# A change to a kernel

A Trainium2 kernel in Tile. Each change is traced through the code before it is run; then its result is given, and at the end why.

## The inputs

From the reference program:

~~~python
D_MODEL = 1024
BATCH = 1
SEQ = 2048
DEPTH = 1
HEAD_DIM = 64
MIX_WIDTH = D_MODEL
N_MIXERS = 4
HEADS_PER_MIXER = MIX_WIDTH // (N_MIXERS * HEAD_DIM)
GROUP_WIDTH = HEADS_PER_MIXER * HEAD_DIM
N_HEADS_TOTAL = N_MIXERS * HEADS_PER_MIXER
QUERY_BLOCK = 128
NUM_BUCKETS = 32
REL_MAX_DIST = 2048
DILATED_CONFIGS = ((128, 1), (512, 4), (2048, 16))
SWA_WINDOW = 128
SWA_KV_HEADS = HEADS_PER_MIXER // 2
DIFF_QK_DIM = HEAD_DIM // 2
CMP_LEN = 32
CMP_STRIDE = 16
CMP_HIDDEN = 256
SLC_BLOCK = 64
SLC_TOPK = 16
NSA_WINDOW = 512
NSA_BRANCHES = 3
RMS_EPS = 1e-6
NEG_INF = -1e30
FORCE_SELECT = 1e9
TINY = 1e-30
PROJ_SIZES = (
    GROUP_WIDTH, GROUP_WIDTH, GROUP_WIDTH,
    GROUP_WIDTH, SWA_KV_HEADS * HEAD_DIM, SWA_KV_HEADS * HEAD_DIM,
    GROUP_WIDTH, GROUP_WIDTH, GROUP_WIDTH,
    GROUP_WIDTH, HEAD_DIM, HEAD_DIM, HEAD_DIM, HEAD_DIM, HEAD_DIM, HEAD_DIM,
    HEADS_PER_MIXER * NSA_BRANCHES,
    MIX_WIDTH,
)
PROJ_WIDTH = sum(PROJ_SIZES)
def setup_inputs(seed: int = 0) -> dict:
    key = jax.random.key(seed)
    ks = jax.random.split(key, 15)
    nrm = lambda k, shape, sc: sc * jax.random.normal(k, shape, jnp.float32)
    return {
        'x': nrm(ks[0], (BATCH, SEQ, D_MODEL), 1.0),
        'rel_bias_table': nrm(ks[1], (NUM_BUCKETS, N_HEADS_TOTAL), 0.5),
        'norm_w': 1.0 + nrm(ks[2], (DEPTH, D_MODEL), 0.02),
        'w_in': nrm(ks[3], (DEPTH, D_MODEL, PROJ_WIDTH), D_MODEL ** -0.5),
        'w_out': nrm(ks[4], (DEPTH, MIX_WIDTH, D_MODEL), MIX_WIDTH ** -0.5),
        'qk_gain': 1.0 + nrm(ks[5], (DEPTH, 8, HEAD_DIM), 0.02),
        'qk_gain_diff': 1.0 + nrm(ks[6], (DEPTH, 2, DIFF_QK_DIM), 0.02),
        'attn_sinks': nrm(ks[7], (DEPTH, HEADS_PER_MIXER), 1.0),
        'diff_lambda': nrm(ks[8], (DEPTH, 4, DIFF_QK_DIM), 0.1),
        'diff_subln': 1.0 + nrm(ks[9], (DEPTH, HEAD_DIM), 0.02),
        'cmp_pos': nrm(ks[10], (DEPTH, 2, CMP_LEN, HEAD_DIM), 0.02),
        'cmp_w1': nrm(ks[11], (DEPTH, 2, CMP_LEN * HEAD_DIM, CMP_HIDDEN), (CMP_LEN * HEAD_DIM) ** -0.5),
        'cmp_b1': nrm(ks[12], (DEPTH, 2, CMP_HIDDEN), 0.02),
        'cmp_w2': nrm(ks[13], (DEPTH, 2, CMP_HIDDEN, HEAD_DIM), CMP_HIDDEN ** -0.5),
        'cmp_b2': nrm(ks[14], (DEPTH, 2, HEAD_DIM), 0.02),
    }
def setup_inputs(seed=0):
    import zlib
    import numpy as np
    out = dict(_drawn_inputs(seed))
    spreads = {}
    factors = {'norm_w': 5.385,
     'qk_gain': 8.0,
     'qk_gain_diff': 8.0,
     'attn_sinks': 8.0,
     'diff_lambda': 4.771,
     'diff_subln': 8.0,
     'cmp_pos': 8.0,
     'cmp_b1': 8.0,
     'cmp_b2': 8.0}
    for name, (base, spread) in spreads.items():
        noise = np.random.default_rng([zlib.crc32(name.encode()), seed]).standard_normal(out[name].shape)
        drawn = base * np.exp(spread * noise) if base else spread * noise
        out[name] = __import__('jax').numpy.asarray(drawn.astype(out[name].dtype))
    for name, factor in factors.items():
        out[name] = (out[name] * factor).astype(out[name].dtype)
    return out
~~~

## The kernel

This version passes the check below. Parts that the changes do not touch are left out, as marked.

~~~python
import math
from contextlib import ExitStack
import numpy as np
import concourse.bass as bass
import concourse.tile as tile
from concourse import mybir
from concourse._compat import with_exitstack
from concourse.masks import make_identity
F32 = mybir.dt.float32
F32R = mybir.dt.float32r
BF16 = mybir.dt.bfloat16
AF = mybir.ActivationFunctionType
OP = mybir.AluOpType
AX = mybir.AxisListType
S = 2048
D = 1024
# ... lines 17 to 19 left out
NEG = -1e30
BIG = 1e9
LOW = -3.0e38
# ... lines 23 to 78 left out
    add = np.where(forced, BIG, np.where(j > cur, NEG, 0.0)).astype(np.float32)
    sel = np.ascontiguousarray(add.reshape(NT, 128, 32)[8:].transpose(1, 0, 2))
    return _onehot(), blk, sel
def rev(t, hi, n):
    stop = hi - n
    return t[:, hi:(stop if stop >= 0 else None):-1]
@with_exitstack
def tile_hybrid_heads(ctx, tc, a):
    nc = tc.nc
    PE, V, A, G = nc.tensor, nc.vector, nc.scalar, nc.gpsimd
    sy = nc.sync
    ctx.enter_context(tc.manual_schedule())
    const = ctx.enter_context(tc.tile_pool(name="const", bufs=1))
    dram = ctx.enter_context(tc.tile_pool(name="dram", bufs=1, space=bass.MemoryType.DRAM))
# ... lines 93 to 101 left out
        def add(self, ready, f, split=False):
# ... lines 103 to 108 left out
    INF = 1e18
# ... lines 110 to 117 left out
    def op(eng, ns, after=0.0):
        T[eng] = max(T[eng], after) + ns
        return T[eng] + 120.0
# ... lines 121 to 126 left out
    def mv(dst, src, after=0.0):
        sy.dma_start(dst, src)
        T["SP"] = max(T["SP"], T["PE"], after) + 475.0
        run = 4.0 * min(dst.shape[-1], src.shape[-1])
        T["DMA"] = max(T["DMA"], T["SP"] + 650.0) + 4.0 * math.prod(dst.shape) / run * (4.7 + 0.0456 * run) / 16
        return T["DMA"] + 1900.0
# ... lines 133 to 146 left out
    def defer(ready, f):
        h = Later(ready, f)
        waiting.append(h)
        return h
    def urg():
        return max(urgent[0][0], at("pt"), free("th", 2) if urgent[0][2] else 0.0)
    def soon():
        return min([h.ready for h in waiting if h.f is not None] + [urg() for u in urgent[:1]] + [INF])
# ... lines 155 to 187 left out
    def free(tag, bufs):
        r = released.setdefault(tag, [])
        return r[len(r) - bufs] if len(r) >= bufs else 0.0
    def alloc(tag, bufs):
        r = released.setdefault(tag, [])
        while free(tag, bufs) == INF:
            force()
        t = free(tag, bufs)
        r.append(INF)
        return tag, len(r) - 1, t
    def release(h, t):
        released[h[0]][h[1]] = t
# ... lines 200 to 239 left out
    def drain(everything=False):
        poll()
        while everything and (waiting or urgent) or any(h.f is not None and not h.filler for h in waiting) or not all(u[3] for u in urgent):
            until = soon()
            while T["PE"] < until and fill_need() <= T["PE"]:
# ... lines 245 to 247 left out
    def drive(units, nbuf=3, depth=2, eager=lambda left: False):
# ... lines 249 to 258 left out
        while len(us) < len(units) or steps or tq or pq or cq:
            poll()
            while not steps and len(us) < len(units) and (
# ... lines 262 to 267 left out
            if pq and (not cq or pq[0][1] < len(us[pq[0][0]]["banks"]) - 1):
                k, bi = pq[0]
                r = max(us[k]["pready"].get(bi, INF), us[k].get("values", float)())
# ... lines 271 to 279 left out
            if fn < INF:
# ... lines 281 to 284 left out
            else:
                c = min(cand) if cand else (INF, 9)
# ... lines 287 to 293 left out
            elif c[1] == 1:
# ... lines 295 to 297 left out
                if bi == len(u["banks"]) - 1:
                    u.get("after", lambda: None)()
# ... lines 300 to 315 left out
    def turn_bank(u, bi):
        tr, rows, _ = u["banks"][bi]
        slot = take("pt")
        ps = ps_t.tile([128, 512], F32, name="pt")
        for x, src in enumerate(tr):
            PE.transpose(ps[:rows, x * 128:(x + 1) * 128], src(), ident)
# ... lines 322 to 325 left out
        u["split"][bi] = (ph, pl)
        A.activation(ph[:rows, :n], ps[:rows, :n], AF.Copy)
        e = op("ACT", av(n), e)
        def low():
            V.tensor_tensor(pl[:rows, :n], ps[:rows, :n], ph[:rows, :n], op=OP.subtract)
            e2 = op("DVE", vv(n), e)
            give(slot, e2)
            u["pready"][bi] = e2
        defer(e, low)
    def prods(u, bi):
        ph, pl = u["split"].pop(bi)
        _, rows, pr = u["banks"][bi]
# ... lines 338 to 343 left out
        for lhsT, c0, wd in pr:
            for x in (ph, pl):
                u["k"] += 1
                PE.matmul(u["po"][:, c0:c0 + wd], lhsT=lhsT(), rhs=x[:rows, col:col + wd],
# ... lines 348 to 350 left out
    def unit(pool, s1, banks, n, ready, close):
        return dict(pool=pool, s1=s1, banks=banks, n=n, ready=ready, close=close, split={}, pready={})
    def o_turn(ot, n, dst, wt=None):
        slot = take("pt")
        ps = ps_t.tile([128, 512], F32, name="pt")
# ... lines 356 to 367 left out
        give(slot, e)
        if wt is not None:
            G.tensor_tensor(dst, dst, wt.unsqueeze(2).broadcast_to([128, n, 64]), op=OP.mult)
            e = op("POOL", 147.0 + 1.67 * n * 64, e)
        return e
    def bc_row(src, n):
        return bass.AP(tensor=src.tensor, offset=src.offset, ap=[[0, 128], [1, n]])
# ... lines 375 to 381 stand in the diff
    re = const.tile([128, NT], F32, name="re")
    gains = const.tile([128, 9], F32, name="gains")
# ... lines 384 to 389 stand in the diff
    GROUPS = {"C": [0, 0, 4, 4], "A": [1, 1, 5, 5], "B": [2, 2, 6], "D": [3, 3, 7, None]}
    fvec = dram.tile([16, LB], F32, name="fvec")
    TQ = {g: dram.tile([256, 2, S], F32, name="tq" + g) for g in "CDAB"}
    TK = {g: dram.tile([KROWS[g], 2, S], F32, name="tk" + g) for g in "CDAB"}
    TC = [dram.tile([128, 16, 128], F32, name="tc%d" % i) for i in range(2)]
    VV = {g: dram.tile([S, VAT[g][1] * 128], F32, name="vv" + g) for g in "CDAB"}
    dg_d = dram.tile([S, 12], F32, name="dg_d")
    blk_d = dram.tile([32, S], F32, name="blk_d")
    gate_d = dram.tile([S, D], F32, name="gate_d")
# ... lines 399 to 405 left out
    def raw(t):
# ... lines 407 to 409 left out
        return mv(dst, bass.AP(tensor=v.tensor, offset=v.offset, ap=[[1, 128], [1, width]]))
    def constant_loads(bp):
        mv(gains, a["gains"])
        mv(post, a["cmp_pos"])
        mv(subln, bc_row(a["diff_subln"], 64))
        mv(sink, bc_row(a["attn_sinks"], 4))
        dl = bp.tile([128, 196], F32, name="dl")
        mv(dl[:, :128], bc_row(a["diff_lambda"], 128))
# ... lines 418 to 424 stand in the diff
        V.tensor_tensor(lp, dl4[:, :, 0, :], dl4[:, :, 1, :], op=OP.mult)
# ... lines 426 to 438 stand in the diff
                V.tensor_copy(tp[r, :], tb[r, :])
                if k < i:
                    V.tensor_tensor(tb[r, :], tb[r, :], tp[r, :], op=OP.subtract)
        e = 0.0
        oh = bp.tile([128, LB], BF16, name="oh")
        yield mv(oh, a["onehot"])
        for b0 in range(0, LB, 2048):
            m = min(2048, LB - b0)
            fs = bp.tile([16, 2048], F32, name="fs", bufs=2)
            for c0 in range(0, m, 512):
# ... lines 449 to 452 left out
                PE.matmul(ps[0:16, :n], lhsT=tp, rhs=oh[:, b0 + c0:b0 + c0 + n], start=True, stop=True)
# ... lines 454 to 458 left out
    wb = const.tile([128, 16 * WMAX], F32R, name="wb")
    px = ctx.enter_context(tc.tile_pool(name="px", bufs=2))
    progress = {}
    GORDER = "CDAB"
# ... lines 463 to 483 left out
    def split_soon(n, c):
        xt_ready[n, c] = INF
# ... lines 486 to 491 left out
    def weights(g, first=None):
# ... lines 493 to 495 left out
        for hf in range(2):
            for k in range(KT):
                wready[g, hf, k] = INF
        def load(i, after=0.0):
            hf, k = divmod(i, KT)
            lo, hi = CH[hf]
            if first:
                rw = first.tile([128, 512], F32, name="raw0", bufs=16)
            else:
                rw = px.tile([128, 512], F32, name="raw", bufs=4)
            e = mv(rw[:, :hi - lo], a["w_" + g][k][:, lo:hi], after)
            if (hf, k) in locked:
                parked[hf, k] = (e, lambda: split(i, rw, e))
            else:
                defer(e, lambda: split(i, rw, e))
        def split(i, rw, e):
            hf, k = divmod(i, KT)
            lo, hi = CH[hf]
            h, l = W[k]
            A.activation(h[:, lo:hi], rw[:, :hi - lo], AF.Copy, scale=nw[:, k:k + 1])
            e = op("ACT", av(hi - lo, 1), e)
            def low():
                V.scalar_tensor_tensor(l[:, lo:hi], rw[:, :hi - lo], nw[:, k:k + 1], h[:, lo:hi],
                                       op0=OP.mult, op1=OP.subtract)
                wready[g, hf, k] = op("DVE", vv(hi - lo) + 62.0, e)
                if i + depth < 2 * KT:
                    load(i + depth, wready[g, hf, k])
            defer(e, low)
        return load
    def project(g, first=None):
# ... lines 526 to 533 left out
        after = GORDER[GORDER.index(g) + 1:][:1]
        def row_scale(t):
            xr = first.tile([128, D], F32, name="xr", bufs=2)
            r = mv(xr, a["x"][t * 128:(t + 1) * 128, :])
            def go():
                sq = first.tile([128, D], F32, name="sqx", bufs=1)
                ss = px.tile([128, 2], F32, name="ssx")
                A.activation(sq, xr, AF.Square, accum_out=ss[:, 0:1])
# ... lines 542 to 544 left out
                G.tensor_tensor(rr[:, t:t + 1], ss[:, 0:1], expo[:, 0:1], op=OP.pow)
                op("POOL", 900.0, e)
            return defer(r, go)
        def evac_qk(t, ps, e, st, keep):
# ... lines 549 to 551 left out
            hs = alloc("sq", 1)
# ... lines 553 to 555 left out
            if g == "D":
                A.activation(st[:, nn:512], st[:, nn:512], AF.Copy, scale=rr[:, t:t + 1])
                op("ACT", av(128, 1))
            ss = px.tile([128, 16], F32, name="ss")
            def two():
# ... lines 561 to 563 left out
                e2 = op("DVE", vv(nn), e)
                release(hs, e2)
                V.tensor_scalar(ss[:, :nh], ss[:, :nh], 1.0 / dh, re[:, t:t + 1], op0=OP.mult, op1=OP.add)
                e2 = op("DVE", 130.0)
                G.tensor_tensor(ss[:, :nh], ss[:, :nh], expo[:, :nh], op=OP.pow)
                e3 = op("POOL", 190.0 * nh + 100.0, e2)
# ... lines 570 to 583 left out
        def values(t, ps, lo, e, then):
            rows = slice(t * 128, (t + 1) * 128)
            r1 = rr[:, t:t + 1]
            vp = ps[:, va - lo:ve - lo].rearrange("p (h d) -> p h d", d=64)
            hd = alloc("vst", 2)
# ... lines 589 to 591 left out
            def low():
                V.scalar_tensor_tensor(vs[:, :nv, 64:128], vp, r1, vs[:, :nv, 0:64], op0=OP.mult, op1=OP.subtract)
                e2 = op("DVE", vv(nv * 64) + 62.0, e)
# ... lines 595 to 600 left out
        def gates(t, ps, e):
            rows = slice(t * 128, (t + 1) * 128)
            e0 = max(ve, 512)
            hd = alloc("gst", 2)
            gt = px.tile([128, 420], F32, name="gst")
# ... lines 606 to 615 left out
        def turn(t3, j, gi, keep):
# ... lines 617 to 625 left out
            dst, r0 = TQ[g] if j < 2 else TK[g], j % 2 * 128
            def split(src, gc, e):
                hd = alloc("th", 2)
                th = px.tile([128, 512], F32R, name="th")
                tl = px.tile([128, 512], F32R, name="tl")
                A.activation(th, src, AF.Copy, scale=gc)
                e = op("ACT", av(512, 1), max(e, hd[2]))
                def low():
                    V.scalar_tensor_tensor(tl, src, gc, th, op0=OP.mult, op1=OP.subtract)
                    e2 = op("DVE", vv(512) + 62.0, e)
                    def go():
                        mv(dst[r0:r0 + 128, 0, s4], raw(th))
                        release(hd, mv(dst[r0:r0 + 128, 1, s4], raw(tl)))
                        stored_one("T", g, t3 // 4)
                    defer(e2, go)
                    give(slot, e2)
                defer(e, low)
# ... lines 643 to 645 left out
            def version(v, e):
                hd = alloc("sq", 1)
# ... lines 648 to 653 left out
                def go():
                    p = t3 // 4
                    e2 = mv(TC[v][:, :, p * 32:(p + 1) * 32], xs.rearrange("p (l c) -> p l c", l=16))
# ... lines 657 to 775 left out
    def give_row(h, t):
        rows, i, n = h
# ... lines 778 to 783 left out
    def row_steps(pool, store, qk, H, t, need, done):
        nk = (t + 1) * 128
        st = {}
        steps = []
        def chunk(ci, k0, n):
            if ci == 0:
                st["row"], st["h"] = store.take(nk)
                st["mx"] = pool.tile([128, 4], F32, name="mx", bufs=8)
# ... lines 792 to 801 left out
            if k0 + n == nk:
                nm = pool.tile([128, 1], F32, name="nm", bufs=8)
                V.tensor_reduce(nm, st["mx"][:, :ci + 1], AX.X, OP.max, negate=True)
# ... lines 805 to 823 left out
    def group_c():
      with tc.tile_pool(name="cs", bufs=1) as cs, tc.tile_pool(name="cw", bufs=2) as cw:
        H = cs.tile([128, S], F32, name="H")
# ... lines 827 to 854 left out
        def make(h, t0):
            rows, part, held = {}, {}, {}
            rt = {}
            den = cw.tile([128, 2, 2], F32, name="den", bufs=6)
# ... lines 859 to 914 left out
            def close(ot):
                O = cw.tile([128, 2, 64], F32, name="O")
# ... lines 917 to 921 left out
                def rest():
                    for i in range(2):
                        A.activation(sq, O[:, i], AF.Square, accum_out=ss[:, i:i + 1])
                    e2 = op("ACT", 2 * av(64, 1), e)
# ... lines 926 to 944 left out
    def compress(cm):
# ... lines 946 to 951 left out
        for ti in range(2):
# ... lines 953 to 966 left out
            def load(c):
                rw = cm.tile([128, 512], F32, name="raw", bufs=2)
# ... lines 969 to 976 left out
            for c in range(8):
                rw, e = raws[c]
# ... lines 979 to 1023 left out
        A.activation(sq, kc, AF.Square, accum_out=ss)
# ... lines 1025 to 1032 left out
        st = {}
# ... lines 1034 to 1050 left out
    def group_d():
      with tc.tile_pool(name="dk", bufs=1) as dk:
# ... lines 1053 to 1093 left out
        with tc.tile_pool(name="dq", bufs=1) as dq, tc.tile_pool(name="dw", bufs=2) as dw:
# ... lines 1095 to 1110 left out
            def win_unit(t):
# ... lines 1112 to 1115 left out
                def scores(h, c):
                    if h == 0 and c == 0:
# ... lines 1118 to 1120 left out
                        st["mx"] = dw.tile([128, 4, 2], F32, name="mxw")
                        st["nm"] = dw.tile([128, 4], F32, name="nmw")
                        st["den"] = dw.tile([128, 4], F32, name="denw", bufs=4)
                    if c == 0:
                        st[h] = dw.tile([128, 640], F32, name="pw%d" % h)
                    P = st[h]
# ... lines 1127 to 1137 left out
                    if c == nch - 1:
                        nm = st["nm"][:, h:h + 1]
                        V.tensor_reduce(nm, st["mx"][:, h, :nch], AX.X, OP.max, negate=True)
# ... lines 1141 to 1160 left out
        with tc.tile_pool(name="ds", bufs=1) as ds_:
          selT = ds_.tile([96, 8, 128], BF16, name="selT")
          VS = ds_.tile([128, 16, 128], F32R, name="VSs")
          H = ds_.tile([128, S], F32, name="Hs")
# ... lines 1165 to 1177 left out
          with tc.tile_pool(name="dc", bufs=2) as dw:
# ... lines 1179 to 1193 left out
            def cmp_unit(t):
                n = 32 * ((8 * t + 8 + 31) // 32)
                st = {}
                def scores():
# ... lines 1198 to 1205 left out
                    P = dw.tile([128, 4, 128], F32, name="pc4", bufs=6)
                    mx = dw.tile([128, 4], F32, name="mxc", bufs=8)
                    den = dw.tile([128, 4], F32, name="denc", bufs=8)
# ... lines 1209 to 1224 left out
                    def weights():
                        for h in range(4):
                            A.activation(P[:, h, :n], P[:, h, :n], AF.Exp, bias=mx[:, h:h + 1],
                                         accum_out=den[:, h:h + 1])
# ... lines 1229 to 1231 left out
                    V.tensor_scalar(st["den"], st["den"], 1e-30, None, op0=OP.max)
# ... lines 1233 to 1239 left out
            def choose(t, P, den, n, selc):
# ... lines 1241 to 1243 left out
                V.reciprocal(rd, den)
                e = op("DVE", 100.0)
                for h in range(4):
                    A.activation(pn[:, h, 1:n + 1], P[:, h, :n], AF.Copy, scale=rd[:, h:h + 1])
                e = op("ACT", 4 * av(n, 1), e)
                picked.append(defer(e, lambda: largest(t, n, selc, e)))
            def largest(t, n, selc, e):
# ... lines 1251 to 1262 left out
                V.tensor_scalar(ng, im, -1.5e30, NEG, op0=OP.is_gt, op1=OP.mult)
                e = op("DVE", 3200.0, e)
                def turn_ng():
# ... lines 1266 to 1268 left out
                    e2 = op("PE", 107.0) + 60.0
                    V.tensor_copy(selT[64:96, t - 8, :], pt[0:32, 0:128])
                    give(slot, op("DVE", vv(128), e2))
# ... lines 1272 to 1276 left out
          with tc.tile_pool(name="dx", bufs=2) as dx:
            start("A", before_a(), more)
            PR = Rows([dx.tile([128, S], F32, name="prow%d" % i, bufs=1) for i in range(4)])
            def make(h, t0):
                rows, rt, held = {}, {}, []
                den = dx.tile([128, 2], F32, name="dens", bufs=6)
                def setup():
                    if t0 == 0 and h:
                        tm["l"] = tm["h"] = INF
                        def pieces():
                            tm["l"] = hankel(H[:, 0:512], 12 + h, "full", 512)
                            tm["h"] = hankel(H[:, 512:S], 12 + h, "full", S - 512, 512)
# ... lines 1289 to 1293 left out
                def done(i):
                    def f(row, hr, nm, nk, e):
                        held.append(hr)
                        A.activation(row[:, :nk], row[:, :nk], AF.Exp, bias=nm, accum_out=den[:, i:i + 1])
                        rt[i] = op("ACT", av(nk, 2), e)
                        rows[i] = row
                    return f
                def need():
                    return max(tm["h" if t0 >= 4 else "l"], sready.get((h, t0 // 4 * 4), INF))
                s1 = [(lambda: 0.0, setup)]
                for i in range(2):
                    t = t0 + i
                    qs = [lambda x=x, t=t: Qc[h, t0 // 4 * 4][x][:, (t % 4) * 128:(t % 4 + 1) * 128] for x in range(2)]
                    s1 += row_steps(dx, PR, [(qs[0], KK[0][:, 0]), (qs[1], KK[0][0:96, 1])], H, t, need, done(i))
                def close(ot):
                    ts = slice(t0, t0 + 2)
                    O = dx.tile([128, 2, 64], F32, name="Os", bufs=4)
                    yp = dx.tile([128, 2, 64], F32, name="yps", bufs=4)
                    mv(yp, dv(yp_d)[:, ts, h * 64:h * 64 + 64])
                    V.reciprocal(den, den)
                    V.tensor_tensor(den, den, sg4[:, ts, h, 1], op=OP.mult)
                    op("DVE", 250.0)
                    e = o_turn(ot, 2, O, den)
                    G.tensor_tensor(O, O, yp, op=OP.add)
                    e = op("POOL", 420.0, e)
                    def store():
                        mv(dv(y_d["D"])[:, ts, h * 64:h * 64 + 64], O)
                        dstored[t0] = dstored.get(t0, 0) + 1
                    closing(defer(e + (LATE if (h, t0) != (3, 14) else 0.0), store))
                u = unit(dx, s1, causal_banks(rows, t0, lambda b: VS[:, b, :]), 2,
# ... lines 1324 to 1333 left out
    def qk_load(h, x):
# ... lines 1335 to 1338 left out
        else:
            c = slice((x - 2) // 2 * n, ((x - 2) // 2 + 1) * n)
            aready[h] = mv(raw(k)[x % 2::2, :, c], TK["A"][h * 64:h * 64 + 64, :, c])
    ORDER = [(h, r, q0) for h in range(4) for r in (16, 4) for q0 in range(0, 16, 4)]
    def v_load(n):
        h, r, q0 = ORDER[n]
        hd = alloc("AV", 4)
        t_ = px.tile([128, 4, 128], F32R, name="th" if hd[1] % 2 else "tl")
# ... lines 1347 to 1349 left out
        vready[h, r, q0] = mv(raw(t_), src, hd[2])
        Vs[h, r, q0] = (t_, hd)
        vnext[0] = n + 1
    vnext = [0]
    def v_more():
        while vnext[0] < len(ORDER) and free("AV", 4) < INF:
            v_load(vnext[0])
    def before_a():
        yield lambda: 0.0 if have_all("B") and not any(f[0] == "B" for f in fillers) else INF
# ... lines 1359 to 1363 left out
    def group_ab():
      with tc.tile_pool(name="aw", bufs=2) as aw, tc.tile_pool(name="as", bufs=1) as as_:
        QK.append((as_.tile([128, S], F32R, name="AQ"), KK[0]))
        Hs[ORDER[0][:2]] = KK[1]
        def h_load(h, r):
            H = as_.tile([128, 256], F32, name="AH", bufs=2)
            hankel(H[:, :128 if r == 16 else 256], h, "a%d" % r, 128 if r == 16 else 256)
            Hs[h, r] = H
        def a_unit(r, q0, setup, room, need, source, stats, close):
            nb = 16 // r
            st = {}
            prevs = [1 if (q0 + j) % nb > 0 else 0 for j in range(4)]
            def scores(half):
# ... lines 1377 to 1384 stand in the diff
                    n = 128 * (1 + prevs[j])
                    s0 = (j % 2) * 256
                    for x in range(2):
                        PE.matmul(ps[:, s0:s0 + n], lhsT=qs(j), rhs=ks(x, j, prevs[j]), start=(x == 0), stop=(x == 1))
                        e = op("PE", mm(n) if r == 1 else max(217.0, 0.92 * n)) + 60.0
# ... lines 1390 to 1406 stand in the diff
            jobs = []
            for j in range(4):
                nxt_ = j < 3 and prevs[j + 1]
                jobs.append((j, [(j, prevs[j])] + ([(j + 1, 0)] if nxt_ else [])))
            if prevs[0]:
                jobs.insert(3, (-1, [(0, 0)]))
            packs, cur, used = [], [], 0
# ... lines 1414 to 1421 left out
            for pk in packs:
                tr = [(lambda j=j, b=b: st["P"][:, j, b * 128:(b + 1) * 128]) for vb, cc in pk for j, b in cc]
                banks.append((tr, 128, [((lambda vb=vb: u["v"](vb)), cc[0][0] * 128, 128 * len(cc)) for vb, cc in pk]))
            u = unit(as_, [(room, setup), (need, lambda: scores(0)), (need, lambda: scores(1))], banks, 4,
                     lambda bi: st["e"] if st.get("half") == 2 else None, close)
            return u
        def make_a(n):
# ... lines 1429 to 1432 left out
            def tiles(O):
                return O[:, q0:q0 + 4] if nb == 1 else O[:, q0 // nb::r]
            def setup():
                if h < 3 and 1 <= n % 8 <= 6:
                    qk_load(h + 1, n % 8 - 1)
                if q0 == 0:
                    res[h, r][1] = alloc("AO", 4)
                    res[h, r][0] = aw.tile([128, 16, 66], F32, name="AO", bufs=4)
                if 4 < n < len(ORDER) - 3 and q0 == 4:
                    h_load(*ORDER[n + 3][:2])
                if n == 16:
                    for j in range(4):
                        BH[j] = as_.tile([128, 256], F32, name="BH%d" % j)
                        hankel(BH[j], 4 + j, "b", 256)
                if n == len(ORDER) - 5:
                    for j in range(4):
                        hankel(raw(A1H(j)), j, "a1", 256)
# ... lines 1450 to 1452 left out
            def source():
                Q, K = QK[h % 2]
                def cols(j, i0, n):
                    rho, i = divmod(q0 + j, nb)
                    c0 = rho + r * 128 * (i - i0)
                    return slice(c0, c0 + (n - 1) * r + 1, r)
                return (lambda j: Q[:, cols(j, 0, 128)]), (lambda x, j, p: K[:, x, cols(j, p, 128 * (1 + p))]), Hs[h, r]
            def after():
                release(Vs[h, r, q0][1], T["PE"])
                defer(T["PE"] + 1500.0, v_more)
            def close(ot):
                O, hd = res[h, r][:2]
                e = o_turn(ot, 4, tiles(O)[:, :, 0:64])
# ... lines 1466 to 1469 left out
                def again():
                    e = mv(*reversed(order(o16_d[h], O)))
                    res[h, 16].append(e)
                def back():
                    e = mv(o16_d[h].rearrange("(p r) c -> p r c", r=16), O)
                    defer(e, again)
                def merge():
# ... lines 1477 to 1479 left out
                    V.tensor_tensor(mn, O[:, :, 65], O16[:, :, 65], op=OP.min)
                    V.tensor_tensor(mg[:, 0], mn, O[:, :, 65], op=OP.subtract)
                    V.tensor_tensor(mg[:, 1], mn, O16[:, :, 65], op=OP.subtract)
                    e1 = op("DVE", 250.0, max(e, e16))
                    def one():
                        A.activation(mg, mg, AF.Exp)
                        e2 = op("ACT", av(32), e1)
                        for i, o in enumerate((O, O16)):
                            G.tensor_tensor(o[:, :, 0:65], o[:, :, 0:65],
                                            mg[:, i].unsqueeze(2).broadcast_to([128, 16, 65]), op=OP.mult)
                        G.tensor_tensor(O[:, :, 0:65], O[:, :, 0:65], O16[:, :, 0:65], op=OP.add)
                        G.tensor_copy(O[:, :, 65], mn)
                        e3 = op("POOL", 3 * 1900.0 + 180.0, e2)
                        release(h16, e3)
                        def go():
                            release(hd, mv(*order(oc_d[h], O)))
# ... lines 1496 to 1506 left out
            def room():
                if not have_all("A"):
                    return INF
                return 0.0 if q0 else free("AO", 4)
            u = a_unit(r, q0, setup, room, lambda: max(at("s"), aready[h]), source,
                       lambda: tiles(res[h, r][0]), close)
            u["after"] = after
            u["values"] = lambda: vready.get((h, r, q0), INF)
# ... lines 1515 to 1521 left out
        def a_load(m):
            q0, h = AORDER[m]
            hd, hr = alloc("A1", 2), alloc("AO", 4)
# ... lines 1525 to 1532 left out
            a1ready[m] = mv(raw(Va[:, :n]), dv(VV["A"])[:, lo:q0 + 4, h * 128:(h + 1) * 128])
            AO = aw.tile([128, 16, 66], F32, name="AO", bufs=4)
            R = AO[:, 0:8].rearrange("p (i t) c -> p i t c", i=2)
# ... lines 1536 to 1540 left out
            As[m] = (Q, K, Va, R, hd, hr, e, lo, Y)
        def a_more():
            while (len(As) < len(AORDER) and AORDER[len(As)][1] in merged and free("A1", 2) < INF
                   and free("AO", 4) < INF):
                a_load(len(As))
        def make_a1(m):
            q0, h = AORDER[m]
            def source():
                Q, K, lo = As[m][0], As[m][1], As[m][7]
                return ((lambda j: Q[:, j * 128:(j + 1) * 128]),
                        (lambda x, j, p: K[:, x, (q0 + j - p - lo) * 128:(q0 + j + 1 - lo) * 128]), raw(A1H(h)))
            def close(ot):
                R = As[m][3]
                e = o_turn(ot, 4, R[:, 0, :, 0:64])
                while pend:
                    pend.pop(0).run()
                pend.append(defer(max(e, As[m][6]), lambda: join(m, q0, h, max(e, As[m][6]))))
            def after():
                release(As[m][4], T["PE"])
# ... lines 1560 to 1567 left out
            u = a_unit(1, q0, setup, lambda: 0.0, lambda: max(at("s"), a1ready.get(m, INF)), source,
                       lambda: As[m][3][:, 0], close)
            u["after"] = after
# ... lines 1571 to 1573 left out
        def join(m, q0, h, e):
            R, Y = As[m][3], As[m][8]
            low, den = R[:, :, :, 65], R[:, :, :, 64]
            ms = as_.tile([128, 2, 4], F32, name="amm", bufs=3)
            mn = as_.tile([128, 4], F32, name="amn", bufs=3)
            dd = as_.tile([128, 2, 4], F32, name="add", bufs=3)
# ... lines 1580 to 1582 left out
            def one():
                A.activation(ms, ms, AF.Exp)
                e1 = op("ACT", av(8) + 20.0, e)
                G.tensor_tensor(dd, ms, den, op=OP.mult)
                e1 = op("POOL", 150.0, e1)
                defer(e1, lambda: two(e1))
            def two(e1):
# ... lines 1590 to 1592 left out
                e2 = op("DVE", 450.0, e1)
# ... lines 1594 to 1596 left out
                half = slice(h % 2 * 64, h % 2 * 64 + 64)
                G.tensor_tensor(Y[:, :, half], R[:, 0, :, 0:64], R[:, 1, :, 0:64], op=OP.add)
                e3 = op("POOL", 2 * 580.0 + 690.0, e2)
                def go():
                    e = mv(dv(y_d["A"])[:, q0:q0 + 4, h * 64 - 64:h * 64 + 64], Y)
                    release(As[m - 1][5], e)
                    release(As[m][5], e)
# ... lines 1604 to 1607 left out
            while pend2:
# ... lines 1609 to 1611 left out
        BH = {}
        BORDER = [(g, t0) for t0 in range(0, 16, 2) for g in range(2)]
        def b_load(g, t0):
            hd = alloc("BK", 2)
# ... lines 1616 to 1620 left out
            T["SP"] = max(T["SP"], hd[2])
            load_q(Qb, "B", 2 * g, 2, t0 * 128, 256)
            load_k(Kb[:, :, :n], "B", g * 64, lo * 128, n)
            bready[g, t0] = mv(raw(Vb)[:, :n // 128], dv(VV["B"])[:, lo:t0 + 2, g * 128:(g + 1) * 128])
            Bs[g, t0] = (Kb, Vb, Qb, lo, hd)
        def b_more():
            while len(Bs) < len(BORDER) and free("BK", 2) < INF:
                b_load(*BORDER[len(Bs)])
        blast = []
        def make_b(n):
            g, t0 = BORDER[n]
            st = {}
            def scores(i):
# ... lines 1634 to 1642 stand in the diff
                slot = take("s")
                ps = ps_s.tile([128, 512], F32, name="s")
                for j in range(2):
                    s0 = j * 256
                    for x, kk in enumerate((Kb[:, 0], Kb[:, 1])):
                        PE.matmul(ps[:, s0:s0 + n], lhsT=Qb[:, j, i * 128:(i + 1) * 128],
                                  rhs=kk[:, (t - pv - lo) * 128:(t + 1 - lo) * 128], start=(x == 0), stop=(x == 1))
# ... lines 1650 to 1668 stand in the diff
            for i in range(2):
                pv = 1 if t0 + i > 0 else 0
                tr = [(lambda i=i, j=j, b=b: st["P"][:, i, j, b * 128:(b + 1) * 128])
                      for b in range(1 + pv) for j in range(2)]
                banks.append((tr, 128, [((lambda i=i, b=b, pv=pv: Bs[g, t0][1][:, t0 + i - pv + b - Bs[g, t0][3], :]),
                                         i * 256, 256) for b in range(1 + pv)]))
            def close(ot):
                O = px.tile([128, 420], F32, name="gst")[:, 0:256].rearrange("p (j d) -> p j d", j=4)
                nm, den = st["nm"], st["den"]
                es = as_.tile([128, 4], F32, name="bes", bufs=2)
                V.tensor_tensor(es.rearrange("p (i j) -> p i j", j=2), nm.rearrange("p (i j) -> p i j", j=2),
                                sink[:, 2 * g:2 * g + 2].unsqueeze(1).broadcast_to([128, 2, 2]), op=OP.add)
                e = op("DVE", 72.0)
                A.activation(es, es, AF.Exp)
                e = op("ACT", 200.0, e)
                V.tensor_tensor(den, den, es, op=OP.add)
                V.reciprocal(den, den)
                op("DVE", 300.0, e)
                e = o_turn(ot, 4, O, den)
                def store():
                    mv(dv(y_d["B"])[:, t0:t0 + 2, g * 128:g * 128 + 128], O.rearrange("p (t j) d -> p t (j d)", j=2))
                    stored[t0] = stored.get(t0, 0) + 1
                while blast:
                    blast.pop(0).run()
                blast.append(defer(e + LATE2, store))
            need = lambda: max(at("s"), bready.get((g, t0), INF))
            u = unit(as_, [(need, lambda: scores(0)), (need, lambda: scores(1))], banks, 4,
                     lambda bi: st.get(bi), close)
            def after():
                release(Bs[g, t0][4], T["PE"])
                defer(T["PE"] + 1500.0, b_more)
            u["after"] = after
# ... lines 1701 to 1706 left out
    OCH = [(k, c) for c in range(2) for k in range(4)]
    OW, oready = {}, {(half, c): INF for half in ("CD", "AB") for c in OCH}
    ROW0 = {"CD": 512, "AB": 0}
    olocked, oparked = set(), {}
    def out_unlock(k):
        for i in [i for i in olocked if 1024 * (i + 1) <= 2 * WMAX * (k + 1)]:
            olocked.discard(i)
            if i in oparked:
                r, f = oparked.pop(i)
                defer(max(r, T["PE"] + 120.0), f)
    def out_first():
        olocked.update(range(8))
        out_weights("CD", [(wb[:, 1024 * i:1024 * i + 512], wb[:, 1024 * i + 512:1024 * i + 1024]) for i in range(8)])
# ... lines 1720 to 1733 stand in the diff
            OW[half, OCH[i]] = (h, l)
# ... lines 1735 to 1740 stand in the diff
        for i in range(OAHEAD):
            load(i)
    def out_proj():
        JOBS = ([(t, ("CD",), a["x"], acc_d) for t in range(OSPLIT)] + [(t, ("AB",), acc_d, a["out"]) for t in range(OSPLIT)]
                + [(t, ("CD", "AB"), a["x"], a["out"]) for t in range(OSPLIT, NT)])
        PARTS = [(t, half) for t, halves, _, _ in JOBS for half in halves]
        Z, R, zready = {}, {}, {}
        at_ = {"load": 0, "part": 0}
        def there(t, half):
            if half == "CD":
                return dstored.get(t // 2 * 2, 0) == 4
# ... lines 1752 to 1758 stand in the diff
            t, half = PARTS[n]
            rows = slice(t * 128, (t + 1) * 128)
# ... lines 1761 to 1776 stand in the diff
            e = op("ACT", av(512), max(e, hd[2]))
# ... lines 1778 to 1783 stand in the diff
                urgent.add(e3, lambda: turn(n, yt), False)
            defer(e, rest)
        def turn(n, yt):
            slot = take("pt")
            ps = ps_t.tile([128, 512], F32, name="pt")
            for i in range(4):
                PE.transpose(ps[:, i * 128:(i + 1) * 128], yt[:, i * 128:(i + 1) * 128], ident)
# ... lines 1791 to 1796 left out
            zready[n] = INF
            def low():
                V.tensor_tensor(yl, ps, yh, op=OP.subtract)
                zready[n] = op("DVE", vv(512), e)
                give(slot, zready[n])
            defer(e, low)
        yield lambda: 0.0 if count.get(("gates",), 0) == 64 else INF
# ... lines 1804 to 1806 left out
        for n, (t, halves, _, dst) in enumerate(JOBS):
            at_["part"] = p0
            prepare()
            for c in range(2):
                ps = None
                for x, half in enumerate(halves):
                    for k in range(4):
                        def need():
                            prepare()
                            return max(zready.get(p0 + x, INF), at("j") if ps is None else 0.0, oready[half, (k, c)])
# ... lines 1817 to 1821 left out
                        ks = slice(k * 128, (k + 1) * 128)
                        for i, (xx, ww) in enumerate(((yh, 0), (yh, 1), (yl, 0))):
                            PE.matmul(ps, lhsT=xx[:, ks], rhs=OW[half, (k, c)][ww], start=(x == 0 and k == 0 and i == 0),
# ... lines 1825 to 1832 left out
                def go(xr=xr, hk=hk, t=t, c=c, dst=dst):
                    release(hk, mv(dst[t * 128:(t + 1) * 128, c * 512:(c + 1) * 512], xr))
                defer(e, go)
            p0 += len(halves)
    with tc.tile_pool(name="first", bufs=1) as fp:
# ... lines 1838 to 1851 left out
def host_arrays(inputs):
# ... lines 1853 to 1859 left out
    two = lambda i, j: np.concatenate([g[:, i], g[:, j]])[:, None]
    gains = np.concatenate([gd[:, 0:1], two(0, 0), two(2, 2), two(4, 4),
                            gd[:, 1:2], two(1, 1), two(3, 3), two(6, 7), np.repeat(g[:, 5], 2)[:, None]], 1)
    arrs = {
# ... lines 1864 to 1866 left out
        "w_out": f("w_out")[0],
        "rel_bias_table": f("rel_bias_table"),
        "gains": gains,
# ... lines 1870 to 1897 left out
~~~

## The check

Each version is built for the chip and then run in the instruction-level simulator with its race detector on. The run must end, and the outputs must be finite and agree with the reference within bounds. A version can fail by a data race, a semaphore race, a deadlock, NaN or inf, wrong values, a read of memory that it has not written, or a refusal by the build. The simulator fills memory that was never written with NaN and refuses most reads of bytes that still belong to an earlier tile. Tile gives a tile its slot at its first write; tiles of one tag take their slots in the order in which the code first writes them, while other ready work may be reordered; a deadlock over slots is found when the kernel is built.

## Change 1, to the kernel above

~~~diff
--- before.py
+++ after.py
@@ -375,7 +375,7 @@
     ident = const.tile([128, 128], F32, name="ident")
     make_identity(nc, ident)
     nw = const.tile([128, KT], F32, name="nw")
-    expo = const.tile([128, 32], F32, name="expo")
+    expo = const.tile([128, 16], F32, name="expo")
     V.memset(expo, -0.5)
     A.activation(expo[:, 0:1], expo[:, 0:1], AF.Copy)
     rr = const.tile([128, NT], F32, name="rr")
@@ -384,6 +384,7 @@
     post = const.tile([128, 32], F32, name="post")
     subln = const.tile([128, 64], F32, name="subln")
     sink = const.tile([128, 4], F32, name="sink")
+    nsink = const.tile([128, 4], F32, name="nsink")
     nlam = const.tile([128, 1], F32, name="nlam")
     gcol = lambda i: gains[:, i:i + 1]
     KROWS = {"C": 256, "A": 256, "B": 128, "D": 128}
@@ -418,7 +419,8 @@
         return dl
     def small_constants(dl):
         V.tensor_scalar(gains[:, 0:1], gains[:, 0:1], 32.0 ** -0.5, None, op0=OP.mult)
-        V.tensor_scalar(gains[:, 1:4], gains[:, 1:4], 0.125, None, op0=OP.mult)
+        V.tensor_scalar(gains[:, 1:3], gains[:, 1:3], -0.125, None, op0=OP.mult)
+        V.tensor_scalar(gains[:, 3:4], gains[:, 3:4], 0.125, None, op0=OP.mult)
         V.tensor_scalar(subln, subln, 0.8, None, op0=OP.mult)
         dl4 = dl[:, :128].rearrange("p (a b c) -> p a b c", a=2, b=2)
         lp = dl[:, 128:192].rearrange("p (a c) -> p a c", a=2)
@@ -426,13 +428,16 @@
         ls = dl[:, 192:196]
         V.tensor_reduce(ls[:, 0:2], lp, AX.X, OP.add)
         A.activation(ls[:, 2:4], ls[:, 0:2], AF.Exp)
+        V.tensor_scalar(nsink, sink, -1.0, None, op0=OP.mult)
         V.scalar_tensor_tensor(nlam, ls[:, 3:4], -0.2, ls[:, 2:3], op0=OP.add, op1=OP.subtract)
     def bias_vectors(bp):
         tb = bp.tile([97, 16], F32, name="tb")
         for i in range(3):
             mv(tb[i * 32:(i + 1) * 32, :], a["rel_bias_table"])
         tp = bp.tile([128, 16], BF16, name="tp")
-        V.memset(tp[96:128, :], NEG)
+        V.memset(tp[96:128, 0:8], -NEG)
+        V.memset(tp[96:128, 8:16], NEG)
+        V.tensor_scalar(tb[0:96, 0:8], tb[0:96, 0:8], -1.0, None, op0=OP.mult)
         for i in range(3):
             r = slice(i * 32, (i + 1) * 32)
             for k in range(i + 1):
@@ -1377,8 +1382,7 @@
                 qs, ks, H = source()
                 if half == 0:
                     st["P"] = aw.tile([128, 4, 256], F32, name="ap", bufs=3)
-                    st["mx"] = aw.tile([128, 4], F32, name="amx", bufs=4)
-                P, mx, O = st["P"], st["mx"], stats()
+                P, O = st["P"], stats()
                 slot = take("s")
                 ps = ps_s.tile([128, 512], F32, name="s")
                 for j in (2 * half, 2 * half + 1):
@@ -1390,17 +1394,15 @@
                 for j in (2 * half, 2 * half + 1):
                     n = 128 * (1 + prevs[j])
                     s0 = (j % 2) * 256
-                    V.tensor_tensor_reduce(P[:, j, :n], ps[:, s0:s0 + n], rev(H, n - 1, n), 1.0, LOW,
-                                           OP.add, OP.max, mx[:, j:j + 1])
+                    V.tensor_tensor_reduce(P[:, j, :n], ps[:, s0:s0 + n], rev(H, n - 1, n), 1.0, -LOW,
+                                           OP.add, OP.min, O[:, j, 65:66])
                     e = op("DVE", vv(n), e)
                 give(slot, e)
-                two = slice(2 * half, 2 * half + 2)
-                V.tensor_scalar(O[:, two, 65], mx[:, two], -1.0, None, op0=OP.mult)
-                e = op("DVE", 72.0, e)
                 def weights():
                     for j in (2 * half, 2 * half + 1):
                         n = 128 * (1 + prevs[j])
-                        A.activation(P[:, j, :n], P[:, j, :n], AF.Exp, bias=O[:, j, 65:66], accum_out=O[:, j, 64:65])
+                        A.activation(P[:, j, :n], P[:, j, :n], AF.Exp, bias=O[:, j, 65:66], scale=-1.0,
+                                     accum_out=O[:, j, 64:65])
                         st["e"] = op("ACT", av(n, 2), e)
                     st["half"] = st.get("half", 0) + 1
                 defer(e, weights)
@@ -1634,9 +1636,9 @@
                 Kb, Vb, Qb, lo, _ = Bs[g, t0]
                 if i == 0:
                     st["P"] = aw.tile([128, 4, 256], F32, name="ap", bufs=3).rearrange("p (i j) c -> p i j c", i=2)
-                    for x in ("mx", "nm", "den"):
+                    for x in ("nm", "den"):
                         st[x] = as_.tile([128, 4], F32, name="b" + x, bufs=5)
-                P, mx, nm, den = st["P"], st["mx"], st["nm"], st["den"]
+                P, nm, den = st["P"], st["nm"], st["den"]
                 t = t0 + i
                 pv = 1 if t > 0 else 0
                 n = 128 * (1 + pv)
@@ -1650,19 +1652,18 @@
                         e = op("PE", mm(n)) + 60.0
                 for j in range(2):
                     s0 = j * 256
-                    V.tensor_tensor_reduce(P[:, i, j, :n], ps[:, s0:s0 + n], rev(BH[2 * g + j], n - 1, n), 1.0, LOW,
-                                           OP.add, OP.max, mx[:, i * 2 + j:i * 2 + j + 1])
+                    V.tensor_tensor_reduce(P[:, i, j, :n], ps[:, s0:s0 + n], rev(BH[2 * g + j], n - 1, n), 1.0, -LOW,
+                                           OP.add, OP.min, nm[:, i * 2 + j:i * 2 + j + 1])
                     e = op("DVE", vv(n), e)
                 give(slot, e)
                 c = slice(i * 2, i * 2 + 2)
-                V.tensor_tensor(nm[:, c], mx[:, c], sink[:, 2 * g:2 * g + 2], op=OP.max)
-                V.tensor_scalar(nm[:, c], nm[:, c], -1.0, None, op0=OP.mult)
-                e = op("DVE", 260.0, e)
+                V.tensor_tensor(nm[:, c], nm[:, c], nsink[:, 2 * g:2 * g + 2], op=OP.min)
+                e = op("DVE", 130.0, e)
                 def weights():
                     for j in range(2):
                         x = i * 2 + j
                         A.activation(P[:, i, j, :n], P[:, i, j, :n], AF.Exp, bias=nm[:, x:x + 1],
-                                     accum_out=den[:, x:x + 1])
+                                     scale=-1.0, accum_out=den[:, x:x + 1])
                         st[i] = op("ACT", av(n, 2), e)
                 defer(e, weights)
             banks = []
@@ -1720,14 +1721,15 @@
     def out_weights(half, places):
         def load(i, after=0.0):
             k, c = OCH[i]
+            hd = alloc("raw", 4)
             rw = px.tile([128, 512], F32, name="raw", bufs=4)
             r0 = ROW0[half] + k * 128
-            e = mv(rw, a["w_out"][r0:r0 + 128, c * 512:(c + 1) * 512], after)
+            e = mv(rw, a["w_out"][r0:r0 + 128, c * 512:(c + 1) * 512], max(after, hd[2]))
             if half == "CD" and i in olocked:
-                oparked[i] = (e, lambda: split(i, rw, e))
+                oparked[i] = (e, lambda: split(i, rw, e, hd))
             else:
-                defer(e, lambda: split(i, rw, e))
-        def split(i, rw, e):
+                defer(e, lambda: split(i, rw, e, hd))
+        def split(i, rw, e, hd):
             h, l = places[i]
             A.activation(h, rw, AF.Copy, scale=0.5)
             e = op("ACT", av(512, 1), e)
@@ -1735,6 +1737,7 @@
             def low():
                 V.scalar_tensor_tensor(l, rw, 0.5, h, op0=OP.mult, op1=OP.subtract)
                 oready[half, OCH[i]] = op("DVE", vv(512) + 62.0, e)
+                release(hd, oready[half, OCH[i]])
                 if i + OAHEAD < 8:
                     load(i + OAHEAD, oready[half, OCH[i]])
             defer(e, low)
@@ -1752,7 +1755,7 @@
             return astored.get(t // 4 * 4, 0) == 4 and stored.get(t // 2 * 2, 0) == 2
         def prepare():
             n = at_["load"]
-            while n < min(len(PARTS), at_["part"] + 3) and (n < 2 or n - 2 in zready) and there(*PARTS[n]):
+            while n < min(len(PARTS), at_["part"] + 3) and (n < 2 or n - 2 in zready) and there(*PARTS[n]) and free("raw", 4) < INF:
                 load(n)
                 n = at_["load"] = n + 1
         def load(n):
@@ -1761,16 +1764,17 @@
             yt = px.tile([128, 512], F32, name="xt")
             for i, g in enumerate(half):
                 mv(yt[:, i * 256:(i + 1) * 256], y_d[g][rows, :])
+            hg = alloc("raw", 4)
             gt = px.tile([128, 512], F32, name="raw", bufs=4)
-            e = mv(gt, gate_d[rows, ROW0[half]:ROW0[half] + 512])
-            defer(e, lambda: gate(n, yt, gt, e))
+            e = mv(gt, gate_d[rows, ROW0[half]:ROW0[half] + 512], hg[2])
+            defer(e, lambda: gate(n, yt, gt, e, hg))
         def r_load(n):
             t, _, src, _ = JOBS[n]
             for c in range(2):
                 hk = alloc("stqk", 5)
                 R[n, c] = (px.tile([128, 512], F32, name="stqk", bufs=5), hk)
                 mv(R[n, c][0], src[t * 128:(t + 1) * 128, c * 512:(c + 1) * 512])
-        def gate(n, yt, gt, e):
+        def gate(n, yt, gt, e, hg):
             hd = alloc("sq", 1)
             th = px.tile([128, 512], F32, name="sq", bufs=1)
             A.activation(th, gt, AF.Tanh, scale=0.5)
@@ -1778,6 +1782,7 @@
             def rest():
                 V.scalar_tensor_tensor(th, th, 1.0, gt, op0=OP.add, op1=OP.mult)
                 e2 = op("DVE", vv(512), e)
+                release(hg, e2)
                 G.tensor_tensor(yt, yt, th, op=OP.mult)
                 e3 = op("POOL", 1250.0, e2)
                 release(hd, e3)
~~~

### Trace

**1. Hunks in order.**
- `expo` in pool `const` goes from 32 to 16 columns.
- New `nsink` [128,4] in `const`.
- `gains[:, 1:3]` is scaled by -0.125 and `gains[:, 3:4]` by 0.125.
- `nsink` is written from `sink`.
- `tp[96:128, 0:8]` gets `-NEG` and columns 8:16 get `NEG`; `tb[0:96, 0:8]` is negated.
- `a_unit`: tag `amx` goes; the reduction becomes min into `O[:, j, 65:66]`; the exponential gets `scale=-1.0`.
- `make_b`: tag `bmx` goes; min into `nm`, then min with `nsink`; `scale=-1.0`.
- `out_weights`, `prepare`, `load(n)`, `gate`: handles `alloc("raw", 4)`, releases, and a `free("raw", 4) < INF` test.

**2. Is `expo` still wide enough?** The printed uses are `expo[:, 0:1]` and `expo[:, :nh]`, the latter paired with `ss[:, :nh]` where `ss = px.tile([128, 16], ...)`. Group C is the widest: head size 32 and 512 columns of q and k give nh = 16. The slice 0:16 fits. Uses in left-out lines cannot be checked. The memset covers the whole smaller tile.

**3. Which groups see the changed gains?** `gains` concatenates `gd[:, 0:1], two(0, 0), two(2, 2), two(4, 4), ...`. `GROUPS` gives A `[1, 1, 5, 5]`, B `[2, 2, 6]`, D `[3, 3, 7, None]`, C `[0, 0, 4, 4]`. Columns 1 and 2 are the q gains of A and B only. Their keys use columns 5 and 6, which stay positive, so q·k changes sign once. D keeps +0.125. The sign survives the split into `th` and `tl`, since both `A.activation(th, src, AF.Copy, scale=gc)` and the subtraction take the same `gc`.

**4. Do the bias columns match?** A loads `hankel(H..., h, ...)` with h = 0..3, and `hankel(raw(A1H(j)), j, "a1", 256)`. B loads `4 + j`, columns 4..7. D loads `12 + h`. With four groups of four heads, C is left with 8..11. Negating 0:8 is exactly A and B. The negation stands after the three `mv(tb[...])` loads and before the loop that makes the bf16 pieces. It touches partitions 0..95, all written by those loads, in place on one tile. Tile orders DMA, DVE, then DVE copy. The residuals `tb - tp` follow the negated value, so the pieces sum to the negated bias.

**5. Mask rows.** The two memsets cover columns 0:8 and 8:16 of partitions 96..127, which is what one memset covered before. The value 1e30 is finite in bf16, and an unselected row multiplies it by 0. A masked A or B entry becomes +1e30, a C or D entry stays -1e30. The start partition 96 is a quadrant start.

**6. Algebra in A.** Let s be the old biased score. `P` now holds -s. The min with seed `-LOW` = 3.0e38 gives -max(s), which is what `O[:, two, 65]` held after the removed negation. The activation computes `func(scale * in + bias)`, as the Trainium skill's ScalarE page states: exp(-(-s) - max) = exp(s - max). A masked entry gives exp(-1e30 - max) = 0. The seed loses to any real score, so no inf arises.

**7. Shape and readers of the new accumulator place.** `stats()` is `tiles(res[h, r][0])`. With r = 16, nb = 1, q0 = 0: `O[:, 0:4]`, and j = 3 writes AO row 3. With r = 4, nb = 4, q0 = 8: `O[:, 2::4]`, rows 2, 6, 10, 14. At q0 = 12 the rows are 3, 7, 11, 15. For r = 1 it is `As[m][3][:, 0]`, four rows. Each `O[:, j, 65:66]` is [128,1] in fp32 SBUF. The merge reads `O[:, :, 65]`, and `join` reads `R[:, :, :, 65]`; both still expect the negative max. No remaining printed line of `a_unit` names `mx`.

**8. Same-engine and cross-engine hazards of that write.** The accumulator output goes to column 65 while ScalarE writes column 64 of the same tile in an earlier half. Different bytes, and Tile tracks both. ScalarE reads column 65 as a pointer bias; the producer is now the DVE reduction itself, a tracked output. The removed `tensor_scalar` was merely another DVE stage between them. The Trainium skill's VectorE page warns that the DRAIN emitted after every DVE op does not make a DVE read of a just-written [P,1] safe; Tile emits the semaphore for such an edge, and for the DVE-to-ScalarE edge here. Closed.

**9. First write of an `AO` slot.** For h's r = 16 tile the first write was the negation after both reductions of a half. It is now the first reduction. `setup` does `alloc("AO", 4)` earlier, and `room` requires `free("AO", 4)` at q0 = 0, so the previous owner's release has already been coded. In `a_load` the alloc also precedes the tile. Moving the write up by a few DVE instructions does not pass any AO reader that is still unwritten.

**10. B.** `nm[:, i*2+j]` gets -max(s) from the reduction, then `min(-max, -sink)` = -max(max(s), sink), equal to the old value. For i = 0, c = 0:2; for i = 1, c = 2:4; each column is reduced before it is read. `close` uses `nm + sink`, and `sink` itself is not altered. `nm` has `bufs=5` as before, and its first write stays at i = 0. `for x in ("nm", "den")` still forms tags `bnm` and `bden`. Both DVE inputs start at partition 0.

**11. `nsink` before its reader.** `mv(sink, bc_row(...))` in `constant_loads` fills all four columns; `small_constants` writes all four of `nsink`; B reads it much later. PSUM remains one input of each reduction, the other being SBUF.

**12. Handles for `raw`.** `alloc` returns `(tag, index, t)`, and `hd[2]`, `hg[2]` are times. `split` takes `hd` and both calls pass it; `gate` takes `hg` and its only printed call passes it. In `low`, `release` precedes `load(i + OAHEAD, ...)`, so that load finds its own handle returned. `rest` releases `hg` after the DVE instruction that reads `gt` last; the POOL multiply reads only `yt` and `th`.

**13. Can `alloc("raw", 4)` spin on parked handles?** `out_first` locks all eight chunks, so the first OAHEAD loads park with handles held. A fifth would call `force()` with nothing able to release. OAHEAD's definition is left out. The real tag has four buffers, and with five loads in a row the fifth DMA would stand ahead of the split that frees the first slot, which may close a cycle if that split also waits on a later load; the earlier build passed. So OAHEAD is likely at most 4, and then the first loads find `len(r) < 4`.

**14. Can nesting trap it?** `gate` holds `hg` and may call `force()` in `alloc("sq", 1)`. That could run an AB `low`, whose `load` needs the fourth-last handle; if that were this `hg`, its release would be below on the stack. It needs an AB load overlapping gates with that exact count. `force` and the start of the AB loads are left out, so the printed lines neither show nor exclude it. `prepare` does not spin: it only skips while `free` is INF and is called again from `need`. The `weights` raws remain outside the count. The count restrains the output loads before a DMA can overtake four unread tiles.

**15. Space.** `expo` loses 64 bytes, `nsink` adds 16, and `amx` and `bmx` go. The sum shrinks apart from any padding, so no space fault follows.

**16. Weighing.** The sign is flipped consistently in q gains, bias, mask, reduction, sink and exponent, and no missed A or B consumer shows. The remaining doubt is the schedule around `raw`, steps 13 and 14, with a build hang as its form. The riskiest new access is the accumulator write to `O[:, j, 65:66]`, closed by `room` returning `free("AO", 4)` and by the merge reading the same negative max. The forecast is a pass.

Verdict before the run: it passes the check (chance of passing: 85 in 100).

### Result

The version passed the check. It also gave the right result on a Trainium2 chip.

## Why change 1 passed

A near version read memory that it had not written, or went out of bounds:

~~~text
RuntimeError: Attempt to read data for sbuf tensor tb_302 (id: 61) accessed memory that's partially uninitialized
~~~

From that version to this one:

~~~diff
--- before.py
+++ after.py
@@ -438,5 +438,5 @@
         V.memset(tp[96:128, 0:8], -NEG)
         V.memset(tp[96:128, 8:16], NEG)
-        V.tensor_scalar(tb[:, 0:8], tb[:, 0:8], -1.0, None, op0=OP.mult)
+        V.tensor_scalar(tb[0:96, 0:8], tb[0:96, 0:8], -1.0, None, op0=OP.mult)
         for i in range(3):
             r = slice(i * 32, (i + 1) * 32)
~~~

The easiest break is the in-place negation of the bias table. `tb` is allocated as `bp.tile([97, 16], ...)`, but the loop `for i in range(3)` loads only `tb[i * 32:(i + 1) * 32, :]`, which is 3 × 32 = 96 partitions, 0 to 95. No printed line writes partition 96. The near version read `tb[:, 0:8]`, 97 partitions, and the simulator stopped with "sbuf tensor tb_302 ... accessed memory that's partially uninitialized". The only differing line is that one, now `tb[0:96, 0:8]`, so the cause is certain. The rule comes from the check and the message: every byte that a VectorE instruction like this one reads must have been written, whether or not its result is used. The later copies read `tb[r, :]` with r inside 0 to 95.

The rest holds by sign. The q gains of A and B, bias columns 0 to 7 and their mask rows are all negated, so a min reduction with seed `-LOW` yields the negative maximum. `scale=-1.0` then restores exp(s - max), as ScalarE computes func(scale * in + bias). `nsink` gives B the same bound as the removed max and negation.

The trace in hindsight. The forecast was right. Step 4 decided it: the negation "touches partitions 0..95, all written by those loads". It did not mention that `tb` has 97 partitions, and step 16 named `O[:, j, 65:66]` as the riskiest access instead. Steps 2, 13 and 14 rested on left-out lines: the group widths and unseen `expo` uses, `OAHEAD`, and `force` with the start of the AB loads. The pass settles the doubt over a build hang on `raw` for this schedule, and that the visible `expo` width suffices. The value of `OAHEAD` itself remains unprinted.

To carry over. When a new whole-tile operation is added to a tile whose loads cover only part of its partitions, compare the operand's partition range with the rows actually written, not with the allocated shape.
